# A change to a kernel

A Trainium2 kernel in raw Bass. Each change is traced through the code before it is run; then its result is given, and at the end why.

## The inputs

From the reference program:

~~~python
D_MODEL = 1024
BATCH = 1
SEQ = 512
DEPTH = 2
CTX_LEN = 256
GRID_W = 64
BLOCK = 128
WINDOW = 128
ROPE_BASE = 10000.0
EPS = 1e-6
NEG_INF = -1e30
H_A = 8
HKV_A = 2
G_A = H_A // HKV_A
HD_A = 64
SCALE_A = HD_A ** -0.5
H_B = 8
Q_LORA = 384
KV_LORA = 256
NOPE_B = 64
ROPE_B = 32
V_B = 64
SCALE_B = (NOPE_B + ROPE_B) ** -0.5
W_C = 512
CONV_K = 3
W_BRANCH = 512
IN_SIZES = (H_A * HD_A, HKV_A * HD_A, HKV_A * HD_A, W_BRANCH,
            Q_LORA, KV_LORA, ROPE_B, W_BRANCH,
            W_C, W_C, W_C, W_BRANCH,
            D_MODEL, D_MODEL, D_MODEL)
D_IN = sum(IN_SIZES)
HEAD_DIM = 64
Q_BLOCK = 128
NEG_BIG = -1e30
F_MIN = 1e-6
A_HEADS = 6
A_KV_HEADS = 2
ROPE_THETA = 10000.0
B_HEADS = 4
B_KEY_DIM = 64
B_CHUNK = 64
C_HEADS = 6
C_KV_HEADS = 2
C_BRANCHES = ((128, 1), (512, 4), (2048, 16))
D_FF = 2816
CONV_W = 3
A_W = A_HEADS * HEAD_DIM
B_W = B_HEADS * HEAD_DIM
B_K = B_HEADS * B_KEY_DIM
C_W = C_HEADS * HEAD_DIM
MIX_W = A_W + B_W + C_W
IN_W = sum(SPLITS)
def setup_inputs(seed=0):
    out = dict(first_inputs(seed))
    for name, value in second_inputs(seed + 1).items():
        if name != "x":
            out[name + "_2"] = value
    return out
def setup_inputs(seed=0):
    import zlib
    import numpy as np
    out = dict(_drawn_inputs(seed))
    spreads = {}
    factors = {'sink': 8.0,
     'g_qa': 8.0,
     'g_kva': 8.0,
     'b_ada_2': 2.681,
     'norm_g_2': 4.975,
     'a_q_norm_2': 8.0,
     'a_k_norm_2': 8.0,
     'b_out_norm_2': 8.0,
     'c_q_norm_2': 8.0,
     'c_k_norm_2': 8.0,
     'conv_b_2': 7.842}
    for name, (base, spread) in spreads.items():
        noise = np.random.default_rng([zlib.crc32(name.encode()), seed]).standard_normal(out[name].shape)
        drawn = base * np.exp(spread * noise) if base else spread * noise
        out[name] = jnp.asarray(drawn.astype(out[name].dtype))
    for name, factor in factors.items():
        out[name] = (out[name] * factor).astype(out[name].dtype)
    return out
~~~

## The kernel

This version passes the check below. Parts that the changes do not touch are left out, as marked.

~~~python
import numpy as np
import concourse.bass as bass
from concourse import mybir
from contextlib import ExitStack
F32 = mybir.dt.float32
F32R = mybir.dt.float32r
I32 = mybir.dt.int32
ALU = mybir.AluOpType
ACT = mybir.ActivationFunctionType
AX = mybir.AxisListType
P = 128
DM = 1024
KD = DM // P
SEQ = 512
CTX = 256
NT = SEQ + CTX
NXB = SEQ // P
# ... lines 18 to 24 left out
Z1 = ("za", "zb", "zc")
HEADS_A, HEADS_B = 8, 8
# ... lines 27 to 85 left out
        half = group // 2
# ... lines 87 to 103 left out
    after = np.where(k <= q, 0.0, NEG).astype(np.float32)
# ... lines 105 to 138 left out
    def up(self, sem, key=None):
        n = self.count[sem.name] = self.count.get(sem.name, 0) + 1
        if key is not None:
            assert (sem.name, key) not in self.events, (sem.name, key)
            self.events[sem.name, key] = n
        return sem, 1
    def at(self, sem, key):
        if sem.name.startswith("evacuated"):
            return self.events["use", key]
        return self.known[sem.name, key] if self.known else 1
    def slot(self, key):
        return self.events["slot", key]
def program(nc, D, out, known, stop=None):
    led = Ledger(known)
    up, at = led.up, led.at
    ctx = ExitStack()
    with ctx:
        BASE = 16544
        ctx.enter_context(nc.sbuf_tensor("arena", [P, int(ARENA_KB * 256)], F32))
        def place(name, shape, kb, dt=F32):
            return nc.alloc_sbuf_tensor_at(name, shape, dt, offset=BASE + int(kb * 1024))
        XT = place("XT", [P, KD, NT], 0)
        R0 = 24
        HH = place("HH", [P, KD, NT], R0, F32R)
        HL = place("HL", [P, KD, NT], R0 + 24, F32R)
        XIN = place("XIN", [P, NTB, DM], R0)
        OUT = place("OUT", [P, KD, NT], R0)
        XOUT = place("XOUT", [P, NXB, DM], R0)
        MA = R0 + 48
        MACC = place("MACC", [P, KD, NT], MA)
        MH = place("MH", [P, KD, NT], MA, F32R)
        WK = MA + 24
# ... lines 171 to 210 left out
        YHE = place("YHE", [P, 4, NT], MA + 60, F32R)
        YLE = place("YLE", [P, 4, NT], MA + 72, F32R)
        SZE = [place(f"SZE{i}", [P, NT], MA + 24 + 3 * i) for i in range(2)]
        SGE = [place(f"SGE{i}", [P, NT], MA + kb) for i, kb in enumerate((30, 45))]
        TME = [place(f"TME{i}", [P, NT], MA + 33 + 3 * i) for i in range(2)]
# ... lines 216 to 224 left out
        QNH = place("QNH", [P, 3, NT], MA, F32R)
        QNL = place("QNL", [P, 3, NT], MA + 9, F32R)
        KVNH = place("KVNH", [P, 2, NT], MA + 18, F32R)
        KVNL = place("KVNL", [P, 2, NT], MA + 24, F32R)
        KR = place("KR", [P, NT], MA + 30)
        QA = place("QA", [P, 4, NT], MA + 33)
        KA = place("KA", [P, NT], MA + 45)
        VA = place("VA", [P, NTB, P], MA + 48)
        QLRAW = place("QLRAW", [P, 3, NT], MA + 51)
        KVRAW = place("KVRAW", [P, 2, NT], MA + 24)
        SQM = [place(f"SQM{i}", [P, NT], MA + 66 + 3 * i) for i in range(3)]
        RSTDK = place("RSTDK", [P, NT], WK + 57)
        VCH = place("VCH", [P, NT], MA + 61)
        T1a = place("T1a", [P, SEQ], MA + 79)
        YUA = place("YUA", [P, 4, NT], MA + 33)
        SA = [place(f"SA{h}", [P, 640], MA + 51 + 2.5 * h) for h in range(2)]
        PA = [[place(f"PA{i}{h}", [P, 640], MA + 56 + 5 * i + 2.5 * h) for h in range(2)] for i in range(2)]
        PTA = [[place(f"PTA{i}{h}", [P, 640], MA + 66 + 5 * i + 2.5 * h) for h in range(2)] for i in range(2)]
# ... lines 243 to 248 stand in the diff
        YUB = place("YUB", [P, 4, NT], MA + 48)
        PRS = [[place(f"PRS{i}{h}", [P, NT], RAWK + 12 + 4 * i + 8 * h) for h in range(2)] for i in range(NWS)]
        PT = [[place(f"PT{i}{h}", [P, NT], MA + 18 + 6 * i + 3 * h) for h in range(2)] for i in range(2)]
        CU = place("CU", [P, NT], WK + 24)
        ZP = place("ZP", [P, NT + 4], WK + 27)
        CV = place("CV", [P, NT], WK + 31)
        MSUM = [place(f"MSUM{i}", [P, CHUNK], MA + 48 + 4 * i) for i in range(2)]
        VROWS = place("VROWS", [P, len(VECTOR_BATCHES) * P], MA + 77)
        WMOD = place("WMOD", [P, FIRST_CHUNKS * KD, CHUNK], MA)
# ... lines 258 to 275 left out
        VN2 = dict(a=place("VNA", [P, NXB, P], R0 + 60), c=place("VNC", [P, NXB, P], R0 + 62))
# ... lines 277 to 288 left out
        VH = place("VH", [P, NXB, 256], B0 + 36)
# ... lines 290 to 316 left out
        product_ready = sem("product_ready")
# ... lines 318 to 340 left out
        to_pe = sem("to_pe")
        to_pool = sem("to_pool")
        act_out = sem("act_out")
        probs_ready = sem("probs_ready")
        pool_out = sem("pool_out")
# ... lines 346 to 355 left out
        PAIRS = [(j, qb) for j in range(HEADS_2 // 2) for qb in range(NXB)]
# ... lines 357 to 364 left out
        for name, kb in (("F0", R0 + 24), ("F1", R0 + 32), ("F2", R0 + 40), ("E0", MA + 24), ("E1", MA + 32), ("E2", MA + 40)):
            SPARE_TILES[name] = (place(f"{name}_H", [P, 1024], kb, F32R), place(f"{name}_L", [P, 1024], kb + 4, F32R))
        for name, kb in (("X0", R0 + 96), ("X1", R0 + 104), ("X2", R0 + 112), ("Y0", R0 + 32), ("Y1", R0 + 40), ("Y2", R0 + 48)):
            SPARE_TILES[name] = (place(f"{name}_H", [P, 1024], kb, F32R), place(f"{name}_L", [P, 1024], kb + 4, F32R))
# ... lines 369 to 380 left out
            else:
                eng.wait_ge(dve_step, at(dve_step, (0, "xc" if context else "x", k)))
        def updated_half(eng, k, p):
            rows = ((1, "post"), "rows")
            if k == KD - 1 and p == 0:
                eng.wait_ge(evacuated[led.slot(rows)], at(evacuated[led.slot(rows)], rows))
            else:
# ... lines 388 to 393 stand in the diff
            return (2, 1, 3, 0)[head % 4]
        def rope_rows(head):
            return slice(32 * rope_group(head), 32 * rope_group(head) + 32)
        def empty_rows(head):
            g = rope_group(head) ^ 1
            return slice(32 * g, 32 * g + 32)
        def vec(name, key, i=0):
            c = COLUMN[name, key] + i
            return VEC[:, c:c + 1]
        def segs(T):
            return [(0, SEQ)] if T == SEQ else [(0, SEQ), (SEQ, CTX)]
# ... lines 405 to 414 left out
        def latent_units(l):
            got = []
            for j in range(HEADS_B // 2):
                for qb in range(NTB if l == 0 else NXB):
                    keys = [(0, SEQ)] if qb < NXB else []
                    got.append((j, qb, keys + [(SEQ, CTX)]))
            return got
        def window_units(l):
            got = []
            for j in range(HEADS_A // 2):
                for qb in range(NTB if l == 0 else NXB):
                    own, after = [(SEQ, CTX)], []
                    if qb < NXB:
                        first = max(qb - 1, 0)
                        own = [(first * P, (qb - first + 1) * P), (SEQ, CTX)]
                        after = [((qb + 1) * P, P)] if qb < NXB - 1 else []
                    tape = 0 if 0 < qb < NXB else P
                    got.append((j, qb, own + after, tape))
# ... lines 433 to 528 left out
        def _(pe):
# ... lines 530 to 532 left out
            def open_group(key, g=None):
                if g is None:
                    if group[0] % 4 == held[0]:
                        group[0] += 1
                    g = group[0] % 4
                    group[0] += 1
                led.events["slot", key] = g
                if uses[g]:
                    pe.wait_ge(evacuated[g], uses[g])
                if other_half[g]:
                    sem, read = other_half[g]
                    pe.wait_ge(sem, at(sem, read))
                    other_half[g] = None
                uses[g] += 1
                led.events["use", key] = uses[g]
                return psum[g] if g < 4 else None
# ... lines 549 to 592 left out
            def gemm1(l, name, j, col, T, new=None, pieces=None, piece=64, midway=None, even=False):
# ... lines 594 to 596 left out
                channels(ps, unit, KD, 0, P, HH, HL, T, new=new, midway=midway, even=even).then_inc(
# ... lines 598 to 933 left out
            def merge(l, b, T, first=None):
                for j in range(4):
# ... lines 936 to 938 left out
                    channels(ps, unit, KD, 0, P, HH, HL, T, even=True).then_inc(*up(product_ready, key))
# ... lines 940 to 1012 left out
            def outputs_by_part():
# ... lines 1014 to 1019 left out
                for m in range(KD):
# ... lines 1021 to 1027 left out
                    channels(ps, held_units[m], KD, 0, P, MH, ML, CTX, midway=midway, tokens0=SEQ).then_inc(
# ... lines 1029 to 1042 left out
            def qr_load(l, t):
                order = sorted(range(4 * t, 4 * t + 4), key=rope_group)
                return [("w_qb", l * 384, 3, head * 96 + 64, 32, P, 32 * i) for i, head in enumerate(order)]
            def latent_projections(l, T, first):
# ... lines 1047 to 1066 left out
                unit = take((l, "wk"), [("w_kvb", l * 256, 2, head * P, 64, 512, 64 * head) for head in range(HEADS_B)])
# ... lines 1068 to 1078 left out
            def latent_attention(l):
# ... lines 1080 to 1082 left out
                def scores(n):
                    j, qb, keys = us[n]
                    if n and us[n - 1][0] != j or n == 0:
                        got((l, "q", j))
                        got((l, "k", j))
                        if j % 2 == 0:
                            pe.wait_ge(to_pe, at(to_pe, (l, "qr", j // 2)))
                            pe.wait_ge(pool_out, at(pool_out, (l, "empty", j // 2)))
# ... lines 1091 to 1096 stand in the diff
                            ins = nc.tensor.matmul(half[:, c:c + m], QS[:, 2 * j + h, qs], KS[2 * j + h][:, start:start + m],
                                                   start=True, stop=True)
                            c += m
                        ins.then_inc(*up(product_ready, ("B", l, n, "s", h)))
                def transposes(n, h):
                    key = ("B", l, n, "s", h)
                    pe.wait_ge(evacuated[led.slot(key)], at(evacuated[led.slot(key)], key))
                    for piece, g, ps, b0, blocks in turned_pieces(h, window_keys(us[n]) // P):
                        open_group(("B", l, n, "t", h, piece), g)
# ... lines 1106 to 1108 left out
                    ins.then_inc(*up(product_ready, ("B", l, n, "t", h)))
                def values(n):
                    j, qb, keys = us[n]
                    for h in range(2):
                        for piece in turned_pieces(h, window_keys(us[n]) // P):
                            got(("B", l, n, "t", h, piece[0]))
# ... lines 1115 to 1117 left out
                    o = [i for i, x in enumerate(parts) if x[0] == j and x[1] <= qb * P < x[1] + x[2]][0]
                    if o >= 2 and qb * P == parts[o][1]:
                        pe.wait_ge(act_out, at(act_out, ("B", l, "sums", o - 2)))
                    c = 512 * (o % 2) + qb * P - parts[o][1]
# ... lines 1122 to 1128 left out
                    ins.then_inc(*up(product_ready, ("B", l, n, "o")))
                pe.wait_ge(to_pe, at(to_pe, (l, "kr")))
                sums = open_group(("B", l, "sums"), 3)
# ... lines 1132 to 1141 left out
            def window_attention(l, unit):
                us, parts = window_units(l), window_sums(l)
                N = len(us)
                def value_channels(ps, k0, k1):
                    for k in range(k0, k1):
                        w = [x[:, k * P:(k + 1) * P] for x in unit]
                        for i, (a, b) in enumerate(((w[0], HH), (w[0], HL), (w[1], HH))):
# ... lines 1149 to 1152 left out
                def scores(n):
                    j, qb, keys, _ = us[n]
                    halves = [open_group(("A", l, n, "s", h), h) for h in range(2)]
                    c = 0
                    for i, (start, m) in enumerate(keys):
                        for h in range(2):
                            hs = slice(64 * h, 64 * h + 64)
                            ins = nc.tensor.matmul(halves[h][:, c:c + m], QA[hs, j, qb * P:(qb + 1) * P],
# ... lines 1161 to 1172 left out
                def values(n):
                    j, qb, keys, _ = us[n]
# ... lines 1175 to 1226 left out
            def spread_sums(l, b, j, T):
                pe.wait_ge(pool_out, at(pool_out, (l, "wide", b, j)))
# ... lines 1229 to 1305 left out
            def wide_spread(l, name, j, ps):
                pe.wait_ge(pool_out, at(pool_out, ("2", l, "wide", name, j)))
# ... lines 1308 to 1349 left out
            def pair_attention(l, a):
                def scores(n):
                    j, qb = PAIRS[n]
                    if n == 0 and a == "a":
                        pe.wait_ge(to_pe, at(to_pe, ("2", l, a, 3, "low")))
                    elif n == 0:
                        pe.wait_ge(pool_out, at(pool_out, ("2", l, a, 3, "low")))
                    if qb == 0:
                        pe.wait_ge(pool_out, at(pool_out, ("2", l, a, j, "low")))
# ... lines 1359 to 1372 left out
                def values(n):
                    j, qb = PAIRS[n]
# ... lines 1375 to 1564 left out
        def _(sp):
# ... lines 1566 to 1632 left out
            for tb in range(NXB):
                sp.wait_ge(act_out, at(act_out, ("outT", tb)))
                sp.dma_start(out[tb * P:(tb + 1) * P, :], XOUT[:, tb, :]).then_inc(out_done, 16)
            sp.wait_ge(out_done, 16 * NXB)
# ... lines 1637 to 1641 left out
            def ahead(key, by=1):
                upto = min(w_index(key) + by, len(split_units) - 1)
                while done[0] <= upto:
                    emit(done[0])
                    done[0] += 1
            return ahead
        @block.scalar
        def _(act):
            A = nc.scalar.activation
            def split_weights(s):
# ... lines 1652 to 1658 left out
                A(weight_tiles(units[n][3])[0][:, 0:used], RAW[n % NRAW][:, 0:used], ACT.Copy).then_inc(*up(w_high))
# ... lines 1660 to 1665 left out
            def value_is_there(n_key, source=None):
                if source:
                    act.wait_ge(evacuated[led.slot(source)], at(evacuated[led.slot(source)], source))
                else:
                    act.wait_ge(split_value, at(split_value, n_key))
            def high(n_key, H, T, source=None):
                n = at_split(n_key)
                value_is_there(n_key, source)
                A(H, GV[n % 2][:, 0:T], ACT.Copy).then_inc(*up(split_high, n_key))
            def high_shifted(key, H, T, shift, source=None, spans=None):
                n = at_split(key)
                value_is_there(key, source)
# ... lines 1678 to 1680 left out
            def square(key, i, x, sq, T, summed_by):
                if i >= 2 and summed_by == "PE":
                    act.wait_ge(product_ready, at(product_ready, (key, "sq", i - 2)))
                elif i >= 2:
# ... lines 1685 to 1699 left out
            for tb in range(NTB):
                ps = ready(("xT", tb))
                A(XT[:, :, tb * P:(tb + 1) * P], ps[:, :].rearrange("p (k t) -> p k t", t=P), ACT.Copy).then_inc(
                    *freed(("xT", tb)))
            value_is_there(None, ("vec", 0))
            act.wait_ge(dve_step, at(dve_step, "zeros"))
            both = VEC[:, COLUMN["c", 0]:COLUMN["c", 0] + 16]
            A(CWIDE[:, :, 0:2], both.rearrange("p (v k) -> p k v", k=KD), ACT.Silu).then_inc(*up(act_out, "silu_c"))
            A(CS[:, 0:16], both, ACT.Silu).then_inc(*up(act_step))
            A(CS[:, 16:24], VEC[:, COLUMN["c2", 0]:COLUMN["c2", 0] + 8], ACT.Silu).then_inc(*up(act_step, "cs"))
# ... lines 1710 to 1719 stand in the diff
                        if n >= 3:
                            act.wait_ge(product_ready, at(product_ready, ("B", l, n - 3, "o")))
                        for piece, _, ps, b0, blocks in turned_pieces(0, window_keys(us[n - 1]) // P)[::-1]:
                            A(PT[(n - 1) % 2][0][:, b0 * P:(b0 + blocks) * P], ps[:, 0:blocks * P], ACT.Copy).then_inc(
                                *freed(key + (piece,)))
                    if n < N:
                        keys = window_keys(us[n])
                        for h in range(2):
                            key = ("B", l, n, "s", h)
                            act.wait_ge(to_act, at(to_act, ("B", l, n, h)))
                            if n >= 2:
                                act.wait_ge(product_ready, at(product_ready, ("B", l, n - 2, "t", h)))
# ... lines 1732 to 1734 left out
                    for o, (j, t0, tn, last) in enumerate(parts):
                        if last == n - 3:
                            act.wait_ge(product_ready, at(product_ready, ("B", l, last, "o")))
                            A(YUB[:, j, t0:t0 + tn], psum[3][:, 512 * (o % 2):512 * (o % 2) + tn], ACT.Copy).then_inc(
                                *(freed(("B", l, "sums")) if o == len(parts) - 1 else up(act_out, ("B", l, "sums", o))))
            def window_attention(l):
                us, parts = window_units(l), window_sums(l)
                N = len(us)
                for n in range(N + 3):
                    if 1 <= n <= N:
# ... lines 1745 to 1748 left out
                        for piece, _, ps, b0, blocks in turned_pieces(0, window_keys(us[n - 1]) // P)[::-1]:
                            A(PTA[(n - 1) % 2][0][:, b0 * P:(b0 + blocks) * P], ps[:, 0:blocks * P], ACT.Copy).then_inc(
# ... lines 1751 to 1761 left out
                    if n == 0:
                        key = (l, "vch", 0)
                        ps = ready(key)
                        A(VCH[:, :], ps[:, 0:NT], ACT.Copy).then_inc(*freed(key))
                        key = (l, "va")
                        ps = ready(key)
                        A(VA[:, :, :].rearrange("p b v -> p (b v)"), ps[:, 0:NT], ACT.Copy).then_inc(*freed(key))
                    if n in (5, 6):
                        high((l, "kvn", n - 5), KVNH[:, n - 5, :], NT)
                    for o, (j, t0, tn, last) in enumerate(parts):
                        if last == n - 3:
                            act.wait_ge(product_ready, at(product_ready, ("A", l, last, "o")))
                            A(YUA[:, j, t0:t0 + tn], psum[3][:, 512 * (o % 2):512 * (o % 2) + tn], ACT.Copy).then_inc(
# ... lines 1775 to 1781 left out
            def z_high(l, b, j, T):
                key = (l, Z1[b], j)
                ahead(key)
                ps = ready(key)
                if j >= 2:
                    value_is_there((l, "y", b, j - 2))
# ... lines 1788 to 1790 left out
                high((l, "y", b, j), merged(b)[0][:, j, 0:T], T)
# ... lines 1792 to 1806 left out
            def first_layer(l):
                T = tokens(l)
                if l == 0:
                    ahead((l, "qlb", 0))
                    for k in range(KD):
                        high_shifted((l, "h", k), HH[:, k, :], NT, lambda s: MOD1[l][:, k, s:s + 1])
                for j in range(3):
# ... lines 1814 to 1817 left out
                    A(QLRAW[:, j, 0:T], ps[:, 0:T], ACT.Copy).then_inc(*freed(key))
                    if j < 2:
                        ahead(key, 3)
                for j in range(4):
# ... lines 1822 to 1824 left out
                    if l and j == 3:
                        root_blocks((l, "prec"), (4, 5))
                        ahead(key)
                        for k in range(KD):
                            high_shifted((l, "hc", k), HH[:, k, :], NT, lambda s: MOD1[l][:, k, s:s + 1],
                                         ((l, "prec"), "rows") if k == KD - 1 else None, [(1, SEQ, CTX)])
                    ahead(key)
                    ps = ready(key)
                    A(QA[:, j, 0:T], ps[:, 0:T], ACT.Copy, scale=0.125).then_inc(*freed(key))
                    if l and j < 2:
                        ahead(key, 2)
                    if l and j == 0:
                        for k in range(KD // 2):
                            updated_tile(act, k, True)
                            square_part((l, "prec"), k, XT[:, k, SEQ:NT], SEQ, CTX, dve_step)
                    if l and j == 1:
                        for k in range(KD // 2, KD):
                            updated_tile(act, k, True)
                            square_part((l, "prec"), k, XT[:, k, SEQ:NT], SEQ, CTX, dve_step)
                for j in range(2):
# ... lines 1845 to 1847 left out
                    A(KVRAW[:, j, :], ps[:, 0:NT], ACT.Copy).then_inc(*freed(key))
# ... lines 1849 to 1852 left out
                for j in range(3):
                    high((l, "qn", j), QNH[:, j, 0:T], T)
# ... lines 1855 to 1857 left out
                A(KR[:, :], ps[:, 0:NT], ACT.Copy).then_inc(*freed(key))
# ... lines 1859 to 1863 left out
                A(KA[:, :], ps[:, 0:NT], ACT.Copy).then_inc(*freed(key))
                ahead((l, "vch", 0))
                window_attention(l)
                for t in range(2):
# ... lines 1868 to 1870 left out
                    A(QRP[:, t, 0:T], ps[:, 0:T], ACT.Copy, scale=SCALE_B).then_inc(*freed(key))
                for j in range(4):
# ... lines 1873 to 1876 left out
                    for head in (2 * j, 2 * j + 1):
                        rows = nope_rows(head)
                        ins = A(QS[rows, head, 0:T], ps[rows, 0:T], ACT.Copy, scale=SCALE_B)
                    ins.then_inc(*freed(key))
                ahead((l, "wk"))
                for j in range(4):
                    key = (l, "k", j)
                    ps = ready(key)
                    if j == 3:
                        act.wait_ge(to_pe, at(to_pe, (l, "kr", "kept")))
                    for head in (2 * j, 2 * j + 1):
                        rows = nope_rows(head)
                        ins = A(KS[head][rows, :], ps[rows, 0:NT], ACT.Copy)
# ... lines 1890 to 1895 stand in the diff
                    A(VB[:, tb, :], ps[:, 0:512], ACT.Copy).then_inc(*freed(key))
                latent_attention(l)
                merge(l, 1, T)
                merge(l, 0, T)
                for j in range(4):
                    key = (l, "cc", j)
                    ahead(key)
# ... lines 1903 to 1906 left out
                    A(in_row(CU, T), in_banks(ps, T), ACT.Copy).then_inc(*freed(key))
# ... lines 1908 to 1914 left out
                for m in range(KD):
# ... lines 1916 to 1921 left out
                    A(OUT[:, m, 0:SEQ], ps[:, 0:SEQ], ACT.Copy).then_inc(*freed(key))
                outputs_by_part()
            def outputs_by_halves():
                post, norm = (1, "post"), ("2", 0, "n", 0)
                entry = [key for key, _, _ in entry_units(norm)]
                def full(m):
                    ps = ready((1, "o", m))
                    square(post, m, ps[:, 0:SEQ], SQ, SEQ, "DVE").then_inc(*up(act_out, (post, "sq", m)))
                    for p in range(2):
                        ins = A(OUTP[p][:, m, half(1)], ps[:, half(p)], ACT.Copy)
                    ins.then_inc(*freed((1, "o", m)))
                def first_half(m):
                    ps = ready((1, "o", m, 0))
                    square_part(post, m, ps[:, 0:HALF], 0, HALF, dve_step)
                    A(OUTP[0][:, m, half(1)], ps[:, 0:HALF], ACT.Copy).then_inc(*freed((1, "o", m, 0)))
                def second_half(m):
                    x = ready((1, "o", m, 1))[:, 512:512 + HALF]
                    A(SECOND_SQ[m - FULL], x, ACT.Square).then_inc(*up(act_out, (post, "sq", m, 1)))
                    A(OUTP[1][:, m, half(1)], x, ACT.Copy).then_inc(*freed((1, "o", m, 1)))
# ... lines 1941 to 1988 left out
            def outputs_by_part():
                def context(m):
                    ps = ready((0, "oc", m))
                    A(OUT[:, m, SEQ:NT], ps[:, 0:CTX], ACT.Copy).then_inc(*freed((0, "oc", m)))
# ... lines 1993 to 2070 left out
            def pair_high(l, a, j):
# ... lines 2072 to 2079 left out
                A(QH2[a][:, j, :], QN2[a][:, j, :], ACT.Copy).then_inc(*up(act_out, ("2", l, a, j, "high")))
# ... lines 2081 to 2104 left out
            def pair_attention(l, a):
                N = len(PAIRS)
                for n in range(N + 3):
                    beside_attention(l, a, n)
                    if 1 <= n <= N:
# ... lines 2110 to 2113 left out
                        A(PT2[(n - 1) % 2][0][:, :], ps[:, 0:512], ACT.Copy).then_inc(*freed(key))
# ... lines 2115 to 2128 left out
                    if n >= 6 and (n - 6) % NXB == 0:
                        j = (n - 6) // NXB
                        act.wait_ge(product_ready, at(product_ready, (a, l, NXB * j + 3, "o")))
                        A(YU2[:, j, :], pair_sums(j), ACT.Copy).then_inc(*up(act_out, (a, l, "sums", j)))
            def first_units(l):
                for name, j in FIRST_UNITS:
# ... lines 2135 to 2151 left out
                    else:
                        A(QH[:, j, :], ps[:, 0:SEQ], ACT.Copy).then_inc(*freed(key))
# ... lines 2154 to 2157 left out
            def beside_kept(l, name, j):
# ... lines 2159 to 2162 left out
                if name[-2:] == "ch":
                    dst = VCHX[{"bi0ch": 0, "bi1ch": 1, "avch": 0, "cvch": 1}[name]]
                    A(dst, halved(ps[:, 0:SEQ]), ACT.Copy).then_inc(*freed(key))
                elif name == "bq":
                    A(QH[:, j, :], ps[:, 0:SEQ], ACT.Copy).then_inc(*freed(key))
# ... lines 2168 to 2171 left out
            def turned(l, name, j):
                a = name[0]
                if name[-2:] == "ch":
                    key = ("2", l, name[:-2])
                    ps = ready(key)
                    if a == "b":
                        t = int(name[2])
                        A(VH[:, :, t * P:(t + 1) * P], ps[:, SEQ:2 * SEQ].rearrange("p (b v) -> p b v", v=P),
                          ACT.Copy).then_inc(*up(act_out, key))
                    else:
                        if a == "c":
                            act.wait_ge(to_pe, at(to_pe, ("2", l, "rope", 3)))
                        A(VN2[a][:, :, :].rearrange("p b v -> p (b v)"), ps[:, SEQ:2 * SEQ], ACT.Copy).then_inc(
                            *up(act_out, key))
                elif (name, j) == ("aq", 3):
                    key = ("2", l, "a", "sums")
                    ps = ready(key)
                    A(HSB[:, :], ps[:, 0:SEQ], ACT.Copy).then_inc(*freed(key))
                elif (name, j) == ("cq", 0):
                    ps = ready(("2", l, "a", "columns"))[:, SEQ:2 * SEQ]
                    A(head_columns_in(HSUM[:, 0:32]), head_columns_of(ps, 0, 4), ACT.Copy).then_inc(
# ... lines 2193 to 2217 left out
            def recurrence(l):
                first_units(l)
                beside_kept(l, *BESIDE[0])
                for s, (t, d, i) in enumerate(ITEMS):
# ... lines 2222 to 2224 left out
                    if is_cross(s):
                        for h in range(2):
                            key = ("2", l, "cross", s, h)
                            ps = ready(key)
                            A(OFF[td % 2][:, h, :], ps[:, 0:768], ACT.Copy).then_inc(*freed(key))
                    if s in (SPAN, 3 * SPAN):
                        key = ("2", l, "pv", td - 1)
                        ps = ready(key)
                        A(OSUM[t], ps[:, 0:SEQ], ACT.Copy).then_inc(*freed(key))
# ... lines 2234 to 2242 left out
                for t in range(2):
                    value_is_there(None, ("2", l, "pv", 2 * t + 1))
                    A(OSQ[t][:, :], OSUM[t], ACT.Square).then_inc(*up(act_out, ("2", l, "b", t, "sq")))
                    if t == 0:
                        ps = ready(("2", l, "c", "sums"))
                        A(HSB[:, :], ps[:, 0:SEQ], ACT.Copy).then_inc(*up(act_out, ("2", l, "c", "copied")))
                pair_high(l, "a", 3)
            def second_layer(l):
# ... lines 2251 to 2276 left out
                for m in range(KD if last else KD - 2):
                    for i in range(3):
                        ahead(("2", l, "down", m, i))
                    if not last:
                        square2(l + 1, 0, m, lambda k: value_is_there(None, ("2", l, "down", k)), "DVE")
# ... lines 2282 to 2290 left out
            for tb in range(NXB):
                key = ("outT", tb)
                ps = ready(key)
                A(XOUT[:, tb, :], ps[:, 0:DM], ACT.Copy).then_inc(*up(act_out, key))
        @block.gpsimd
        def _(pool):
            def split_weights(s):
# ... lines 2298 to 2305 left out
                nc.gpsimd.tensor_tensor(wl[:, 0:used], RAW[n % NRAW][:, 0:used], wh[:, 0:used].bitcast(F32),
                                        ALU.subtract).then_inc(*up(w_low))
            ahead = make_ahead(pool, split_weights)
            def low(key, L, H, T):
                n = at_split(key)
                pool.wait_ge(split_high, at(split_high, key))
                nc.gpsimd.tensor_tensor(L, GV[n % 2][:, 0:T], H.bitcast(F32), ALU.subtract).then_inc(
                    *up(split_low, key))
            def widened(l, b, j, T):
                if j >= 2:
                    pool.wait_ge(product_ready, at(product_ready, (l, "yN", b, j - 2)))
                elif b == 0:
# ... lines 2318 to 2321 left out
                spread_columns(SGE[j % 2][:, 0:T], columns).then_inc(*up(pool_out, (l, "wide", b, j)))
# ... lines 2323 to 2327 left out
            def gates(l, b, T):
                for m0 in range(0, KD, 2):
# ... lines 2330 to 2332 left out
                    if b == 2:
                        for m in (m0, m0 + 1):
                            low((l, "m", m), ML[:, m, 0:T], MH[:, m, 0:T], T)
            def first_layer(l):
# ... lines 2337 to 2342 left out
                for j in range(3):
                    low((l, "qn", j), QNL[:, j, 0:T], QNH[:, j, 0:T], T)
# ... lines 2345 to 2347 left out
                for j in range(2):
                    low((l, "kvn", j), KVNL[:, j, :], KVNH[:, j, :], NT)
# ... lines 2350 to 2353 left out
                for t in range(2):
                    pool.wait_ge(w_low, led.count[w_low.name])
                    for head in range(4 * t, 4 * t + 4):
                        nc.gpsimd.memset(QS[empty_rows(head), head, 0:T], 0.0).then_inc(
                            *up(pool_out, (l, "empty", t) if head % 4 == 3 else None))
                        pool.wait_ge(pool_out, led.count[pool_out.name])
                    ahead((l, "wq", t))
                ahead((l, "wk"))
                ahead((l, "wv"))
# ... lines 2363 to 2368 stand in the diff
                    widened(l, b, 1, T)
                    for j in range(4):
                        ahead((l, Z1[b], j), 2 if j < 3 else 1)
                        low((l, "y", b, j), YLE[:, j, 0:T], YHE[:, j, 0:T], T)
                        if j < 2:
                            widened(l, b, j + 2, T)
                    gates(l, b, T)
                for j in range(4):
                    for name in ("cc", "uc", "bc", "zc"):
                        ahead((l, name, j), 2 if name == "zc" else 1)
                    low((l, "y", 2, j), YL[:, j, 0:T], YH[:, j, 0:T], T)
# ... lines 2380 to 2413 left out
            def clear_diagonal(l, td):
# ... lines 2415 to 2418 left out
                nc.gpsimd.memset(DIAG[td % 2][:, :], 0.0).then_inc(*up(pool_out, ("2", l, "clear", td)))
            def pair_low(l, a, j):
                pool.wait_ge(act_out, at(act_out, ("2", l, a, j, "high")))
                nc.gpsimd.tensor_tensor(QL2[a][:, j, :], QN2[a][:, j, :], QH2[a][:, j, :].bitcast(F32),
                                        ALU.subtract).then_inc(*up(pool_out, ("2", l, a, j, "low")))
            def wide(l, name, j, columns):
                spread_columns(WIDE2[name, j][:, :], columns).then_inc(*up(pool_out, ("2", l, "wide", name, j)))
            def recurrence(l):
# ... lines 2427 to 2442 left out
                for j in range(2):
                    low(("2", l, "mix", "b", j), XL2[:, 3 + j, :], XH2[:, 3 + j, :], SEQ)
# ... lines 2445 to 2478 left out
        def _(dve):
# ... lines 2480 to 2531 left out
            def apply_norm(keys, x, scale, shift, rstd, H, L, T, rows=None, spans=None):
# ... lines 2533 to 2537 left out
                def low(k):
# ... lines 2539 to 2675 left out
            def latent_attention(l):
                us = latent_units(l)
                N = len(us)
                for n in range(N + 1):
                    if n < N:
                        keys = window_keys(us[n])
                        for h in range(2):
                            ps = ready(("B", l, n, "s", h))
                            V.tensor_reduce(NMAX[:, 2 * n + h:2 * n + h + 1], ps[:, 0:keys], AX.X, ALU.max,
                                            negate=True).then_inc(*up(to_act, ("B", l, n, h)))
                    if n >= 1:
                        key = ("B", l, n - 1, "t", 1)
                        dve.wait_ge(product_ready, at(product_ready, key))
                        if n >= 3:
                            dve.wait_ge(product_ready, at(product_ready, ("B", l, n - 3, "o")))
# ... lines 2691 to 2696 left out
                V.reciprocal(RINVB[:, 0:2 * N], RSUM[:, 0:2 * N]).then_inc(*up(to_pe, ("B", l, "inv")))
# ... lines 2698 to 2703 left out
            def window_attention(l):
# ... lines 2705 to 2707 left out
                for n in range(N + 1):
                    if n < N:
                        j, qb, _, tape = us[n]
                        keys = window_keys(us[n])
                        for h in range(2):
# ... lines 2713 to 2716 left out
                            low = l * HEADS_A + j + 4 * h
# ... lines 2718 to 2780 left out
            def first_layer(l):
                T = tokens(l)
                scale, shift = lambda k, s: SCG[:, k, s:s + 1], lambda k, s: MOD1[l][:, k, s:s + 1]
                if l == 0:
                    first_modulation()
                    pre_gains(0)
                    apply_norm([(l, "h", k) for k in range(KD)], XT, scale, shift, RSTD, HH, HL, NT)
                    keep_vectors(1, len(VECTOR_BATCHES))
                    dve.wait_ge(rope_in, 48)
                else:
                    inverse_blocks((l, "pre"), (0, 1, 2, 3))
                    apply_norm([(l, "h", k) for k in range(KD)], XT, scale, shift, None, HH, HL, SEQ, ((l, "pre"), "rows"))
                    for i in range(1, 6):
                        add_part((0, "postc"), i, SEQ, CTX)
                    inverse_blocks((0, "postc"), (4, 5))
                    ready(((0, "postc"), "rows"))
                    for k in range(KD):
                        update(0, k, "oc", "xc", 1, SEQ, CTX, ((0, "postc"), "rows"))
                        if 2 <= k < KD - 1:
                            add_part((l, "prec"), k - 1, SEQ, CTX)
                    inverse_blocks((l, "prec"), (4, 5))
                    apply_norm([(l, "hc", k) for k in range(KD)], XT, scale, shift, None, HH, HL, NT,
                               ((l, "prec"), "rows"), [(1, SEQ, CTX)])
# ... lines 2804 to 2817 left out
                rotate_a(l, 4)
                window_attention(l)
                latent_keys(l, HEADS_B - 2)
                for t in range(2):
                    own((l, "qr", t))
                    rotate_q(l, t, T)
                dve.wait_ge(product_ready, at(product_ready, (l, "q", 3)))
# ... lines 2825 to 2830 stand in the diff
                        pair_gate(l, b, j, T)
                        if l and b and j == 0:
                            modulation_biases(ATTENTION_ROWS[len(ATTENTION_ROWS) // 2:])
                    gates(l, b, T)
                for j in range(4):
                    ends = [0, SEQ + 1] + ([SEQ + 2, NT + 3] if T == NT else [])
                    for e in ends:
# ... lines 2838 to 2841 left out
                    spans = [(0, SEQ, 1)] + ([(SEQ, CTX, SEQ + 3)] if T == NT else [])
# ... lines 2843 to 2929 left out
            def apply_half(norm, p, stride, between):
# ... lines 2931 to 2934 left out
                def low(k):
                    key = ("2", l, "h", i, p, k)
                    dve.wait_ge(split_high, at(split_high, key))
                    V.scalar_tensor_tensor(HL2[:, k, where], value_of[k][:, where], MOD2[l][:, 24 * i + k:24 * i + k + 1],
                                           HH2[:, k, where].bitcast(F32), ALU.add, ALU.subtract).then_inc(*up(norm_low, key))
# ... lines 2940 to 3025 left out
            def pair_attention(l, a):
                N = len(PAIRS)
                for n in range(N + 1):
                    if n < N:
                        j, qb = PAIRS[n]
# ... lines 3031 to 3057 left out
            def distances(l, s):
# ... lines 3059 to 3071 left out
                V.tensor_tensor(dd, pref, ref.to_broadcast([P, SEQ // width, width]), ALU.subtract).then_inc(
# ... lines 3073 to 3084 left out
            def keep_level(l, s):
# ... lines 3086 to 3093 left out
                else:
                    dve.wait_ge(pool_out, at(pool_out, ("2", l, "clear", td)))
# ... lines 3096 to 3120 left out
            def recurrence(l):
# ... lines 3122 to 3168 left out
                dve.wait_ge(act_out, at(act_out, ("2", l, "a", 3, "high")))
                V.tensor_tensor(QL2["a"][:, 3, :], x, QH2["a"][:, 3, :].bitcast(F32), ALU.subtract).then_inc(
# ... lines 3171 to 3270 left out
~~~

## The check

Each version is built for the chip and then run in the instruction-level simulator with its race detector on. The run must end, and the outputs must be finite and agree with the reference within bounds. A version can fail by a data race, a semaphore race, a deadlock, NaN or inf, wrong values, a read of memory that it has not written, or a refusal by the build. The simulator fills memory that was never written with NaN and refuses most reads of bytes that still belong to an earlier tile. The race detector takes semaphore waits and drains, with what follows from them, as order. Queue order serves between TensorE's matmuls and transposes, except in the row-tile case below; on another engine it does not order a compute instruction's write after an earlier compute instruction's read, whatever the distance. It also counts as data races, when nothing orders them, two engines on one PSUM bank and 32-partition quadrant, reads included; two matmuls from different row tiles of one tiling mode into one bank and quadrant; and two Pool instructions in which different Q7 cores both read or both write the same 16 partitions, the cores being counted from each operand's start partition. A wait on an engine's compute instruction covers its earlier compute instructions. Most reads of SBUF or PSUM bytes last written under another tensor's name are refused, padding included.

## Change 1, to the kernel above

~~~diff
--- before.py
+++ after.py
@@ -243,6 +243,10 @@
         TAPE = place("TAPE", [P, 640], MA + 76)
         QS = place("QS", [P, HEADS_B, NT], MA + 48)
         KS = [place(f"KS{h}", [P, NT], MA + kb) for h, kb in enumerate((0, 3, 6, 9, 12, 15, 45))] + [KR]
+        QSL = place("QSL", [P, HEADS_B, NT], MA + 48, F32R)
+        KSL = [place(f"KSL{h}", [P, NT], MA + kb, F32R) for h, kb in enumerate((0, 3, 6, 9, 12, 15, 45, 30))]
+        KHI = [x[:, 3 * m:3 * m + 3, SEQ:NT] for x in (HH, HL) for m in range(2)]
+        QHI = [x[:, 2 * m:2 * m + 2, SEQ:NT] for x, m in ((HH, 3), (HL, 3), (QSL, 0), (QSL, 1))]
         QRP = place("QRP", [P, 2, NT], MA + 72)
         T1 = place("T1", [P, SEQ], MA + 78)
         VB = place("VB", [P, NTB, 512], MA + 72)
@@ -388,6 +392,12 @@
                 eng.wait_ge(dve_step, at(dve_step, (1, "x", k, p)))
         def latent_probs(l, n, h):
             return PRS[probs_slot[l]][h] if n % 2 else GV[h]
+        def high_slot(head):
+            return head % 4
+        def by_chunks(x):
+            return x.rearrange("p (a b) -> p a b", b=CTX)
+        def query_high(head, qb):
+            return QHI[high_slot(head)][:, qb // 2, qb % 2 * P:qb % 2 * P + P]
         def nope_rows(head):
             return slice(64 * (head % 2), 64 * (head % 2) + 64)
         def rope_group(head):
@@ -1091,6 +1101,22 @@
                         if j == 0:
                             pe.wait_ge(to_pe, at(to_pe, (l, "kr", "kept")))
                     qs = slice(qb * P, (qb + 1) * P)
+                    if l:
+                        for h in range(2):
+                            head = 2 * j + h
+                            if qb == 0 and j == 0:
+                                pe.wait_ge(to_pe, at(to_pe, (l, "low", head)))
+                            elif qb == 0:
+                                pe.wait_ge(pool_out, at(pool_out, (l, "low", head)))
+                            half = open_group(("B", l, n, "s", h), h)
+                            key_high, key_low = KHI[high_slot(head)], by_chunks(KSL[head][:, :])
+                            for i, (q, k) in enumerate(((query_high(head, qb), key_high), (QSL[:, head, qs], key_high),
+                                                        (query_high(head, qb), key_low))):
+                                for a, b in ((0, 2), (2, 3)):
+                                    ins = nc.tensor.matmul(by_chunks(half[:, CTX * a:CTX * b]), q, k[:, a:b, :],
+                                                           start=i == 0, stop=i == 2)
+                            ins.then_inc(*up(product_ready, ("B", l, n, "s", h)))
+                        return
                     for h in range(2):
                         half, c = open_group(("B", l, n, "s", h), h), 0
                         for start, m in keys:
@@ -1710,10 +1736,20 @@
             root((0, "pre"), NT, DM, RSTD)
             act.wait_ge(dve_step, at(dve_step, "lb_max"))
             A(LB[:, 8:16], LB[:, 0:8], ACT.Exp).then_inc(*up(act_out, "lb_exp"))
+            def latent_highs(l, head):
+                if head == 4:
+                    act.wait_ge(pool_out, at(pool_out, (l, "empty", 1)))
+                if head >= 4:
+                    act.wait_ge(product_ready, at(product_ready, ("B", l, NXB * (head // 2 - 1) - 1, "s", 1)))
+                s = high_slot(head)
+                A(QHI[s], by_chunks(QS[:, head, 0:SEQ]), ACT.Copy).then_inc(*up(act_out))
+                A(KHI[s], by_chunks(KS[head][:, :]), ACT.Copy).then_inc(*up(act_out, (l, "high", head)))
             def latent_attention(l):
                 us, parts = latent_units(l), window_sums(l)
                 N = len(us)
                 for n in range(N + 3):
+                    if l and n < N - NXB and n % NXB < 2:
+                        latent_highs(l, 2 * (n // NXB + 1) + n % NXB)
                     if 1 <= n <= N:
                         key = ("B", l, n - 1, "t", 0)
                         act.wait_ge(product_ready, at(product_ready, key))
@@ -1890,6 +1926,10 @@
                     ins.then_inc(*freed(key))
                 ahead((l, "wv"))
                 act.wait_ge(to_pe, at(to_pe, (l, "qr", 1)))
+                if l:
+                    act.wait_ge(pool_out, at(pool_out, (l, "empty", 0)))
+                    latent_highs(l, 0)
+                    latent_highs(l, 1)
                 for tb in range(NTB):
                     key = (l, "vb", tb)
                     ps = ready(key)
@@ -2363,6 +2403,15 @@
                 for b in (1, 0):
                     if b:
                         ahead((l, Z1[b], 0))
+                        if l:
+                            for head in range(2, HEADS_B):
+                                pool.wait_ge(act_out, at(act_out, (l, "high", head)))
+                                s = high_slot(head)
+                                nc.gpsimd.tensor_tensor(by_chunks(QSL[:, head, 0:SEQ]), by_chunks(QS[:, head, 0:SEQ]),
+                                                        QHI[s].bitcast(F32), ALU.subtract).then_inc(*up(pool_out))
+                                nc.gpsimd.tensor_tensor(by_chunks(KSL[head][:, :]), by_chunks(KS[head][:, :]),
+                                                        KHI[s].bitcast(F32), ALU.subtract).then_inc(
+                                    *up(pool_out, (l, "low", head)))
                         pool.wait_ge(to_pe, at(to_pe, ("B", l, "inv")))
                     widened(l, b, 0, T)
                     ahead((l, Z1[b], 0))
@@ -2825,6 +2874,14 @@
                 for head in range(HEADS_B - 2):
                     ins = latent_keys(l, head)
                 ins.then_inc(*up(to_pe, (l, "kr", "kept")))
+                if l:
+                    for head in range(2):
+                        dve.wait_ge(act_out, at(act_out, (l, "high", head)))
+                        s = high_slot(head)
+                        V.tensor_tensor(by_chunks(QSL[:, head, 0:SEQ]), by_chunks(QS[:, head, 0:SEQ]),
+                                        QHI[s].bitcast(F32), ALU.subtract).then_inc(*up(to_pe))
+                        V.tensor_tensor(by_chunks(KSL[head][:, :]), by_chunks(KS[head][:, :]), KHI[s].bitcast(F32),
+                                        ALU.subtract).then_inc(*up(to_pe, (l, "low", head)))
                 latent_attention(l)
                 for b in (1, 0):
                     for j in range(4):
~~~

### Trace

1. The hunks in diff order.
 - Tiles: `QSL` aliases `QS` (MA+48, 24 KiB), and `KSL[0..7]` alias `KS[0..7]`. `KHI` has four slots in HH/HL rows 0:3 and 3:6, columns 512:768. `QHI` has slots in HH 6:8, HL 6:8, QSL 0:2 and QSL 2:4, columns 512:768.
 - Helpers: `high_slot`, `by_chunks`, `query_high`.
 - PE `scores`: for l=1, three float32r products per head into psum[h], after `to_pe` or `pool_out` waits on `(l,"low",head)`.
 - ACT: `latent_highs`, called inside `latent_attention` for heads 2..7 and before the `vb` loop for heads 0 and 1. It increments `act_out`.
 - Pool: subtractions for heads 2..7, placed after `ahead((l, Z1[b], 0))` and before the `inv` wait. They increment `pool_out`.
 - DVE: subtractions for heads 0 and 1, incrementing `to_pe`.

2. Space and shapes. No tile lies outside bytes already used. A KHI slot is 3×256 = 768 = NT. A QHI slot is 2×256 = 512 = SEQ. `query_high(head, 3)` is chunk 1, columns 128:256, which are queries 384:512. The shapes agree.

3. PSUM. For a in (0,2) the output is half[:,0:512], one bank; for (2,3) it is 512:768, the next bank. i=0 starts both banks and i=1,2 add to them. No start clears a partial sum in the same bank. Keys keep the order 0:512 then 512:768, as in `keys`. This closes.

4. Arithmetic. high·high + low·high + high·low leaves out only low·low. The 32 empty rows of QS are zero, so their high and low are zero. The K empty rows were already read by the earlier full-height matmul. No loss of accuracy shows.

5. Are the context columns of HH/HL free? In layer 1 the later users named are `merge` and the `cc` group, both with T=SEQ. ACT reaches `latent_highs(1, 0)` after `ready((1,"k",3))`, so the earlier PE reads of context columns are done. QS columns 512:768 are not written for T=SEQ, and the YUB parts of layer 1 should cover 0:512. QHI slots 2 and 3 stay intact.

6. Aliasing by name. QS[:, head, 0:512] is last written as QS when ACT and the subtraction read it, then becomes QSL, and PE reads QSL. KR becomes KSL7 only at head 7, after `latent_keys` has read KR. This closes.

7. Slot reuse. Loop n=0,1 gives heads 2,3; n=4,5 gives 4,5; n=8,9 gives 6,7. Head 4 waits for scores 4·1−1 = 3, and head 6 for scores 7. Slots 0,1 are last read by scores 3, and slots 2,3 by scores 7. PE scores waited on the low values, so the subtractions' reads of the slots are covered too. At n=4 ACT has already passed `to_act` of unit 3, so this wait cannot stop it.

8. Does ACT see its own KS[0] writes before `latent_highs(1,0)`? The `(l,"k",0)` copies increment `evacuated`. ACT later waits for product k3, whose PE group may or may not reuse k0's slot: that depends on `held`. `ahead((l,"wv"))` also holds unseen waits. The Trainium skill's VectorE page says a same-engine read after write needs a semaphore, and names a ScalarE case. This one stays possible, not shown.

9. DVE at heads 0,1: it waits `act_out` `(l,"high",head)`, which follows both ACT copies. PE at n=0 waits `to_pe` `(l,"low",0)` and `(l,"low",1)`. ACT emits these highs before `vb`, so no loop of waits arises here.

10. When does Pool reach the heads 2..7 loop? Its order is `ahead((l,"wk"))`, `ahead((l,"wv"))`, then for b=1 `ahead((l,"zb",0))`, and only then the new loop. `ahead(key, by=1)` emits every unit up to `w_index(key) + 1`. With unit order wk, wv, zb0, zb1, call wv's index w. `ahead(wv)` emits through w+1, which is zb0. `ahead(zb0)` emits through w+2, the unit after zb0. The list of units is left out; this order follows the use order of the printed lines.

11. What does that emission need? Pool's `split_weights` computes `wl = RAW − wh`, with wh written by ACT's `split_weights`, whose copy increments `w_high`. Pool therefore must hold for ACT's copy of unit w+2.

12. When does ACT emit unit w+2? Before attention its last call is `ahead((l,"wv"))`, reaching w+1. The `vb` loop makes no call in its printed lines. ACT's `latent_attention` prints no `ahead`, apart from three omitted lines at the exponential. The next call is `ahead(key)` in `z_high`, key `(l,"zb",0)`, reached from `merge(l, 1, T)` after `latent_attention(l)` has returned. So `w_high` for w+2 comes after ACT's whole attention.

13. Following layer 1: PE does scores 0..3 with heads 0,1, whose lows come from DVE. At n=4, qb=0 and j=1, PE executes `pe.wait_ge(pool_out, at(pool_out, (1,"low",2)))`. Pool has issued nothing for head 2: it holds at the split of unit w+2. ACT passes n=0..3, and at n=4 scores 3 is complete, so head 4's high is written. To finish its attention it also needs `to_act` for unit 4, which DVE sends only after product `("B",1,4,"s",0)`. PE never issues that product. The cycle is PE ← Pool `low` 2 ← `w_high` of w+2 ← ACT after attention ← DVE `to_act` 4 ← PE scores 4.

14. Could the older code have met the same cycle? There Pool's next step was only the wait for `inv`, and nothing in the attention needed Pool after its split of zb0. Pool could hold until ACT reached `z_high`. The new loop makes attention depend on Pool work behind that hold. Layer 0 skips the loop and is unaffected.

15. Weighing. Banks, shapes, names and slot reuse close. The KS[0] read of step 8 is only possible. The cycle of step 13 is met on every schedule, if the unit after zb0 is first split by ACT in `z_high`, as the printed calls indicate. The remaining doubt is the omitted unit list. The forecast is that layer 1's latent attention stops at the first unit of its second head pair.

Verdict before the run: it deadlocks (chance of passing: 24 in 100).

### Result

The version failed with a data race.

~~~text
RaceCondition: Single-core race (core 0)
READ(KS0_141) without proper synchronization with prior op WRITE(KS0_141) which is Activation instruction #593, but this READ is only synchronized with Activation instructions through #591.
Prior Instruction I-21449 : ACT Activation wait:S[product_ready]>=517 out=[dt.float32@KS0_141_set:[[768, 64], [1, 768]]] in=[dt.float32@ps3_set:[[1024, 64], [1, 768]], 0, 1, 0] func=ActivationFunctionType.Copy 
Current Instruction I-21467 : ACT Activation out=[dt.float32r@HH_50_set+512:[[6144, 128], [768, 3], [1, 256]]] in=[dt.float32@KS0_141_set:[[768, 128], [1, 768]], 0, 1, 0] func=ActivationFunctionType.Copy  update:S[act_out]++1
~~~

## Trying a fix

Step 8: #593 copies `ps3` to `KS0`; `latent_highs` reads it with ACT known through #591. Waiting for `(l, "k", 3)` evacuation covers all K copies. Step 13's likely separate cycle, absent from the message, is also removed by subtracting before Pool's `ahead((l, Z1[b], 0))`.

~~~diff
--- before.py
+++ after.py
@@ -1928,4 +1928,5 @@
                 act.wait_ge(to_pe, at(to_pe, (l, "qr", 1)))
                 if l:
+                    value_is_there(None, (l, "k", 3))
                     act.wait_ge(pool_out, at(pool_out, (l, "empty", 0)))
                     latent_highs(l, 0)
@@ -2403,5 +2404,4 @@
                 for b in (1, 0):
                     if b:
-                        ahead((l, Z1[b], 0))
                         if l:
                             for head in range(2, HEADS_B):
@@ -2413,4 +2413,5 @@
                                                         KHI[s].bitcast(F32), ALU.subtract).then_inc(
                                     *up(pool_out, (l, "low", head)))
+                        ahead((l, Z1[b], 0))
                         pool.wait_ge(to_pe, at(to_pe, ("B", l, "inv")))
                     widened(l, b, 0, T)
~~~

The wait counts the `evacuated` increment after the last K copy, so every `KS` copy is complete before the first high; it needs only work already issued. Pool's subtractions now precede the split that likely waits for ACT's `z_high`, and its later split is needed only after attention. No space changes. Remaining risks are left-out users of the context columns of `HH` and `HL`, and a further unordered overlap hidden by the early stop. Chance of passing: 73 in 100.

The patched version passed the check.

The run confirms that the race is gone; the patched version was not run on a chip. The wait for `(l, "k", 3)` is real completion order. The first two heads' highs need only group 0's copies; the highs of heads 2 to 7 read those of the other groups. Pool's move rests on left-out unit order. No run tested either hunk alone, so the cycle of step 13 is not proven.

## Why change 1 failed

A ScalarE read of bytes that ScalarE wrote needs a semaphore wait or drain that orders it, directly or through other waits, after that write's completion; queue order does not serve. The race detector enforces this, and the Trainium skill's VectorE page also names a semaphore as a cure for a stale same-engine read after write, though it says one intervening DVE op removes it too. Before the change PE read `KS`, after waits of its own.

Chip harm is unclear: the page's ScalarE case is an accumulator output used as the next `scale`, and here seven other K copies stand between.

The trace in hindsight. Step 8 reached the exact pair, then left it as "possible, not shown". It made the order depend on whether `(l,"k",3)` reused k0's slot. `open_group` takes `group[0] % 4`, so four consecutive groups with no slot held occupy four different slots, and k3's wait likely concerns an older group. The message agrees: ACT is known through #591, and the copy is #593. No printed ACT wait between the copy and the read names `evacuated` for k0 or a later K group, which was a reason to rank the race first.

Step 15 ranked by certainty of the deadlock and ignored time. The race lies at `latent_highs(l, 0)`, before any scores of layer 1's latent attention, while the cycle needs scores unit 4.

That cycle was not run. In the patched version Pool's subtractions stand before `ahead((l, Z1[b], 0))`, so its hold can no longer delay them. The run does not tell whether the failing version had the cycle.

To carry over. When a new ScalarE instruction reads a tile that ScalarE wrote earlier, find the explicit drain or the wait that orders it after that write: a wait on its own count, on that of a later ScalarE compute instruction, or on another engine's instruction that itself comes after the write by waits. If order would come only through PSUM slot reuse, count the slots. When two faults are forecast, also ask which the run meets first.
